# A change to a kernel

A Trainium2 kernel in raw Bass. Each change is traced through the code before it is run; then its result is given, and at the end why.

## The inputs

From the reference program:

~~~python
D_MODEL = 2048
BATCH = 1
SEQ = 256
DEPTH = 1
GRID_W = 64
CTX_LEN = 256
N_MIXERS = 3
N_LAYERS_A = (DEPTH + 2) // N_MIXERS
N_LAYERS_B = (DEPTH + 1) // N_MIXERS
N_LAYERS_C = DEPTH // N_MIXERS
NORM_EPS = 1e-6
ROPE_THETA = 10000.0
SSM_D_INNER = 2 * D_MODEL
SSM_HEAD_DIM = 64
SSM_HEADS = SSM_D_INNER // SSM_HEAD_DIM
SSM_STATE = 128
SSM_GROUPS = 8
SSM_CONV = 3
SSM_CHUNK = 128
SSM_CONV_DIM = SSM_D_INNER + 2 * SSM_GROUPS * SSM_STATE
SSM_IN_DIM = SSM_D_INNER + SSM_CONV_DIM + 2 * SSM_HEADS
HEAD_DIM = 128
WIN_HEADS = D_MODEL // HEAD_DIM
WIN_KV_HEADS = 4
WINDOW = 128
BLOCK = 128
DIFF_HEADS = D_MODEL // (2 * HEAD_DIM)
MOE_GROUPS = 4
MOE_EXPERTS_PER_GROUP = 8
MOE_EXPERTS = MOE_GROUPS * MOE_EXPERTS_PER_GROUP
MOE_TOP_K = 2
MOE_D_FF = D_MODEL // 4
MOE_BLOCK = 128
F32 = jnp.float32
kernel_name = "hybrid_ssd_swa_diffattn_hmoe_dit"
~~~

The reference program's inputs, by name, type and shape:

~~~text
x: float32 [1, 256, 2048]
c: float32 [1, 2048]
ctx: float32 [1, 256, 2048]
c_ctx: float32 [2048]
ada_w: float32 [1, 2048, 12288]
ada_b: float32 [1, 12288]
norm_g: float32 [1, 2, 2048]
ssm_w_in: float32 [1, 2048, 10368]
ssm_conv_w: float32 [1, 3, 6144]
ssm_conv_b: float32 [1, 6144]
ssm_a_log: float32 [1, 2, 64]
ssm_dt_bias: float32 [1, 2, 64]
ssm_d: float32 [1, 64]
ssm_norm_g: float32 [1, 4096]
ssm_w_out: float32 [1, 4096, 2048]
win_w_qkv: float32 [0, 2048, 3072]
win_q_g: float32 [0, 128]
win_k_g: float32 [0, 128]
win_sinks: float32 [0, 16]
win_w_out: float32 [0, 2048, 2048]
diff_w_qkv: float32 [0, 2048, 6144]
diff_q_g: float32 [0, 128]
diff_k_g: float32 [0, 128]
diff_lam: float32 [0, 4, 128]
diff_subln_g: float32 [0, 256]
diff_w_out: float32 [0, 2048, 2048]
moe_w_group: float32 [1, 2048, 4]
moe_b_group: float32 [1, 4]
moe_w_expert: float32 [1, 2048, 32]
moe_b_expert: float32 [1, 32]
moe_w_gate: float32 [1, 32, 2048, 512]
moe_w_up: float32 [1, 32, 2048, 512]
moe_w_down: float32 [1, 32, 512, 2048]
~~~

## The kernel

This version passes the check below. Parts that the changes do not touch are left out, as marked.

~~~python
from contextlib import ExitStack
import numpy as np
import concourse.bass as bass
from concourse import mybir
F32 = mybir.dt.float32
F32R = mybir.dt.float32r
I32 = mybir.dt.int32
U32 = mybir.dt.uint32
ALU = mybir.AluOpType
ACT = mybir.ActivationFunctionType
AX_X = mybir.AxisListType.X
P = 128
EPS = 1e-6
NEG = -1.0e30
CHUNKS = [("B", 0), ("C", 0), ("x", 0), ("z", 0), ("z", 1), ("x", 1), ("z", 2), ("z", 3), ("x", 2), ("x", 3)]
NCH = len(CHUNKS)
CONV_AT = {0: 0, 1: 1, 2: 2, 5: 3, 8: 4, 9: 5}
TURN_AT = {0: 0, 2: 1, 5: 2, 8: 3, 9: 4}
NCONV, NTURN = len(CONV_AT), len(TURN_AT)
TURN_BEFORE = {0: -1, 2: 1, 5: 0, 8: 2, 9: 3}
NADA = 8
ADA_STEP = {0: 0, 1: 1, 2: 2, 3: 3, 5: 4, 6: 5, 7: 6, 8: 7}
LOADS = [("w", 0)] + [t for n in range(NCH - 1) for t in [("w", n + 1)] + ([("a", ADA_STEP[n])] if n in ADA_STEP else [])]
RAW = 3
SLOTS = 64
def build(nc, t):
    D = t["x"].shape[2]
    L = t["x"].shape[1]
    LC = t["ctx"].shape[1]
    T = L + LC
    KC = D // P
    TT = L // P
    DI = t["ssm_norm_g"].shape[1]
    IC = DI // P
    HEADS = t["ssm_d"].shape[1]
    CD = t["ssm_conv_w"].shape[2]
    GN = (CD - DI) // 2
    GROUPS = GN // P
    R = HEADS // GROUPS
    GC = IC // GROUPS
    NG, NE, EPG = t["moe_w_group"].shape[2], t["moe_w_expert"].shape[2], t["moe_w_expert"].shape[2] // t["moe_w_group"].shape[2]
    FF = t["moe_w_gate"].shape[3]
    FC = FF // P
    ROWS = 2 * L
    RPAD = ROWS + SLOTS
# ... lines 46 to 49 left out
    FRONT = ADA1 + 1
    FSLOT = [0, 1, 2, 3, 4, 5, 6] * 2 + [7, 8, 3, 4, 5, 6, 7, 8, 3, 4, 5, 6, 7, 8, 4, 6, 7, 8, 4]
    FNTH = [FSLOT[:pos].count(FSLOT[pos]) for pos in range(len(FSLOT))]
    PRE = RAW * FSLOT.count(0)
    assert len(FSLOT) == FRONT and FSLOT.count(0) == FSLOT.count(1) == FSLOT.count(2)
    BLOCK_PAIRS = [(j, NB1 // 2 + j) for j in range(NB1 // 2)]
    A1_ORDER = [blk for pair in BLOCK_PAIRS for blk in pair]
    DT_POS = 4 * NB1 // 2
    SMALL = 9
    assert PRE % RAW == 0 and len(LOADS) % RAW == 0
    OUT0 = PRE + len(LOADS) * GROUPS
    OTILES = [(nb, q) for nb in range(2) for q in range(GROUPS - 1)] + [(0, GROUPS - 1), (1, GROUPS - 1)]
    OTILES += [(nb, q) for nb in range(2, 4) for q in range(GROUPS)]
    NOT = len(OTILES)
    OLAST = {nb: max(i for i, x in enumerate(OTILES) if x[0] == nb) for nb in range(4)}
    M_END = 1 + NCH * GROUPS + NOT
    M_OUT = 1 + NCH * GROUPS
    HALF = R // 2
    QW = KC // 4
    NQ = 4
    NT = 2 * NQ + FC
    WC = 3 * P
    w_in = t["ssm_w_in"][0].rearrange("(k p) n -> p k n", p=P)
    ada_w = t["ada_w"][0].rearrange("(k p) n -> p k n", p=P)
    def ada_tile(blk, q):
        return ada_w[:, 4 * q:4 * q + 4, bass.ds(512 * blk, 512)]
# ... lines 76 to 80 left out
    def w_in_at(g, n):
        kind, c = CHUNKS[n]
        return {"z": Z0 + 512 * g + P * c, "x": X0 + 512 * g + P * c, "B": B0 + P * g, "C": C0 + P * g}[kind]
    def conv_col(g, n):
        kind, c = CHUNKS[n]
        return {"x": GC * g + c, "B": IC + g, "C": IC + GROUPS + g}[kind]
    with ExitStack() as ctx:
        def sb(name, shape, dt=F32):
            return ctx.enter_context(nc.sbuf_tensor(name, shape, dt))
        def sem(name):
            return ctx.enter_context(nc.semaphore(name))
# ... lines 92 to 107 left out
        arow = sb("arow", [P, 512])
        dcol = sb("dcol", [P, IC])
        dtb = sb("dtb", [P, 1])
        alog = sb("alog", [P, 1])
# ... lines 112 to 118 left out
        KB = 1024
        base = (nc.sbuf_base + 63) // 64 * 64
        ARENA = 197 * KB
        arena = ctx.enter_context(nc.sbuf_tensor("arena", [P, (ARENA + 64) // 4], F32))
        def at(name, kb, shape, dt=F32):
            size = int(np.prod(shape[1:])) * 4
            assert kb * KB + size <= ARENA, name
            return nc.alloc_sbuf_tensor_at(name, shape, dt, offset=base + int(kb * KB))
        hTh = at("hTh", 0, [P, KC, T], F32R)
        hTl = at("hTl", 32, [P, KC, T], F32R)
        raw = at("raw", 64, [P, RAW, D])
        whi = at("whi", 88, [P, 2, D], F32R)
        wlo = at("wlo", 104, [P, 2, D], F32R)
# ... lines 132 to 136 left out
        wts = at("wts", 152, [P, R, WC])
        zs = at("zs", 164, [P, GC, L])
        dx = at("dx", 168, [P, GC, L])
        st = at("st", 172, [P, 2, 512])
        bT = at("bT", 176, [P, L])
# ... lines 142 to 148 left out
        cbm = at("cbm", 192, [P, 2, WC])
        ybuf = at("ybuf", 195, [P, 2, L])
        ylb = at("ylb", 195, [P, 2, L], F32R)
        xrows = at("xrows", 120, [P, 4, D])
        fr = [at(f"fr{i}", kb, [P, D]) for i, kb in enumerate((16, 24, 48, 56, 136, 144))]
        xnT = at("xnT", 152, [P, KC, T])
        prow = at("prow", 184, [P, 3, P])
        sqr0 = at("sqr0", 186, [P, D])
        dtw = at("dtw", 120, [P, 8, T])
        a1rows = at("a1rows", 186, [P, 2, 512])
        cpad = at("cpad", 194, [P, KC, 32])
        drow = at("drow", 196, [P, HEADS])
        yh = at("yh", 0, [P, IC, L], F32R)
        yl = at("yl", 32, [P, IC, L], F32R)
        ysq = at("ysq", 152, [P, 2, L])
        a2c = arow[:, 0:ADA2]
        a2row = arow[0:ADA2, P:2 * P]
        gate_b = at("gate_b", 164, [P, D])
        scale_b = at("scale_b", 172, [P, D])
        shift_b = at("shift_b", 180, [P, D])
        x1 = at("x1", 136, [P, TT, D])
        h2 = at("h2", 120, [P, TT, D])
        sqr1 = at("sqr1", 0, [P, D])
        h2T = at("h2T", 32, [P, KC, L])
        rw = at("rw", 188, [P, KC, NG + NE])
        rbias = at("rbias", 190.5, [P, NG + NE])
# ... lines 175 to 200 left out
        banks = [ctx.enter_context(nc.psum_tensor(f"bank{i}", [P, 512], F32)) for i in range(8)]
        TURN, CBK, STK = banks[3], banks[4], [banks[5], banks[4]]
        ADAK = banks[2]
        ADAC = banks[2][:, 0:16]
        cum_d = nc.dram_tensor("cum_d", (P, L), F32, kind="Internal").ap()
        yh_d = nc.dram_tensor("yh_d", (DI, L), F32, kind="Internal").ap()
        yl_d = nc.dram_tensor("yl_d", (DI, L), F32, kind="Internal").ap()
        mod_d = nc.dram_tensor("mod_d", (ADA2, P), F32, kind="Internal").ap()
# ... lines 209 to 212 left out
        s_const = sem("s_const")
        s_raw = [sem(f"s_raw{i}") for i in range(RAW)]
        s_ptr = sem("s_ptr")
        s_cvec = sem("s_cvec")
# ... lines 217 to 232 left out
        s_wh = sem("s_wh")
# ... lines 234 to 276 left out
        s_yld = [sem(f"s_yld{i}") for i in range(GROUPS)]
        s_ysq = sem("s_ysq")
        s_yss = sem("s_yss")
        s_yt = sem("s_yt")
        s_ysum = sem("s_ysum")
# ... lines 282 to 330 left out
        def a_view(slot):
            return raw[:, slot, :].rearrange("p (k n) -> p k n", k=4)
        def w_view(ring, slot):
            return ring[:, slot, :].rearrange("p (k n) -> p k n", k=KC)
        def front_tile(pos):
            j = FSLOT[pos]
            return raw[:, j, :] if j < RAW else fr[j - RAW][:, :]
        def front_sem(pos):
            j = FSLOT[pos]
            return s_raw[j] if j < RAW else s_fr[j - RAW]
        def raw_of(pos):
            return pos % RAW
        def raw_count(idx3, pos):
            return 16 * (idx3 + pos // RAW + 1)
        POS = {x: i for i, x in enumerate(LOADS)}
        def group_raw(g):
            return PRE // RAW + (len(LOADS) // RAW) * g
        @block.sync
        def _(sp):
            def front_load(pos):
                if pos == DT_POS:
                    src = w_in[:, :, DT0:DT0 + P]
                    dst = front_tile(pos).rearrange("p (k n) -> p k n", k=KC)
                else:
                    a = pos - (pos > DT_POS)
                    src = ada_tile(A1_ORDER[a // 4], a % 4)
                    dst = front_tile(pos).rearrange("p (k n) -> p k n", k=4)
                sp.dma_start(dst, src).then_inc(front_sem(pos), 16)
            def front_free(pos):
                if pos == DT_POS:
                    sp.wait_ge(s_lo, 1)
                    return
                for i in range(4):
                    sp.wait_ge(s_ada[i], pos - (pos > DT_POS) + 1)
# ... lines 365 to 376 left out
            def slot_free(g, pos, first):
                if pos >= RAW:
                    (kind, n), bg = LOADS[pos - RAW], g
                elif not first:
                    (kind, n), bg = LOADS[pos - RAW + len(LOADS)], g - 1
                else:
                    front_free(max(q for q in range(FRONT) if FSLOT[q] == pos))
# ... lines 384 to 389 left out
            def group_loads(g, first=False):
                for pos, (kind, n) in enumerate(LOADS):
                    if first and pos == 0:
                        continue
                    slot_free(g, pos, first)
                    if kind == "w" and CHUNKS[n] == ("z", 0):
                        src = w_in[:, :, bass.ds(g * 256 + g * 256, P)]
                    elif kind == "w":
                        src = w_in[:, :, bass.ds(w_in_at(g, n), P)]
                    else:
                        src = ada_tile(2 * g + (NB1 + n // 4), n % 4)
                    sp.dma_start(a_view(raw_of(pos)) if kind == "a" else w_view(raw, raw_of(pos)), src).then_inc(s_raw[raw_of(pos)], 16)
            group_loads(0, first=True)
            with sp.Fori(1, GROUPS) as g:
                group_loads(g)
            def y_load(g):
                for i in range(2):
                    sp.wait_ge(s_yst[i], 16 * 4 * (g + 1) + 16)
                for src, dst in ((yh_d, yh), (yl_d, yl)):
                    sp.dma_start(dst[:, GC * g:GC * g + GC, :].bitcast(F32),
                                 src[512 * g:512 * g + 512, :].rearrange("(c p) t -> p c t", p=P)).then_inc(s_yld[g], 16)
            for i, (nb, q) in enumerate(OTILES):
                if i < RAW:
                    bk, bn = LOADS[len(LOADS) - RAW + i]
                    if bk == "w":
                        sp.wait_ge(s_lo, NCH * (GROUPS - 1) + bn + 2)
                    else:
                        for c in range(4):
                            sp.wait_ge(s_ada[c], NADA * (GROUPS - 1) + ADA1 + bn + 1)
                else:
                    sp.wait_ge(s_lo, M_OUT + i - RAW + 1)
                sp.dma_start(a_view(raw_of(OUT0 + i)), w_out[:, 4 * q:4 * q + 4, 512 * nb:512 * nb + 512]).then_inc(s_raw[raw_of(OUT0 + i)], 16)
                if i == RAW - 1:
                    sp.wait_ge(s_win, M_OUT)
                    for g in range(GROUPS - 1):
                        y_load(g)
                if i == OLAST[0] - 1:
                    y_load(GROUPS - 1)
                    sp.dma_start(x1[:, :, :], t["x"][0].rearrange("(t p) d -> p t d", p=P)).then_inc(s_xres, 16)
                    sp.dma_start(rw[:, :, 0:NG], t["moe_w_group"][0].rearrange("(k p) n -> p k n", p=P)).then_inc(s_rwl, 16)
                    sp.dma_start(rw[:, :, NG:NG + NE], t["moe_w_expert"][0].rearrange("(k p) n -> p k n", p=P)).then_inc(s_rwl, 16)
                    sp.dma_start(rbias[:, 0:NG], t["moe_b_group"][0].partition_broadcast(P)).then_inc(s_rwl, 16)
                    sp.dma_start(rbias[:, NG:NG + NE], t["moe_b_expert"][0].partition_broadcast(P)).then_inc(s_rwl, 16)
            def up_gate(e, j):
                src, q = (w_gate, w_up)[j % 2], j // 2
                sp.dma_start(wt[j][:, :].rearrange("p (c n) -> p c n", c=QW),
                             src[e, :, QW * q:QW * q + QW, :].rearrange("o p c n -> (o p) c n")).then_inc(s_wt[j], 16)
            def down(e, f):
                sp.dma_start(wt[2 * NQ + f][:, :], w_down[e, :, f:f + 1, :].rearrange("o p f n -> (o p) (f n)")
                             ).then_inc(s_wt[2 * NQ + f], 16)
# ... lines 440 to 472 left out
        def _(pool):
# ... lines 474 to 491 left out
            def load_bc(s, hf):
                for d in range(2):
                    src = cum_d[bass.ds(R * s + (d * HEADS + HALF * hf), HALF), :].rearrange("a b -> (a b)").partition_broadcast(P)
                    dst = bc[:, d * HALF:(d + 1) * HALF, :].rearrange("p a b -> p (a b)")
                    pool.dma_start(dst, src).then_inc(s_bc, 16)
            def bc_other_half(s):
                pool.wait_ge(s_seg, 2 * s + 1)
                pool.wait_ge(s_ebc, 2 * s + 1)
                load_bc(s, 1)
            def y_stores(s):
                for c in range(GC):
                    pool.wait_ge(s_yout, GC * s + c + 1)
                    pool.dma_start(yh_d[bass.ds(512 * s + P * c, P), :], yhb[:, c % 2, :].bitcast(F32)).then_inc(s_yst[c % 2], 16)
                    pool.dma_start(yl_d[bass.ds(512 * s + P * c, P), :], ylb[:, c % 2, :].bitcast(F32)).then_inc(s_yst[c % 2], 16)
            load_bc(0, 0)
            with pool.Fori(0, GROUPS - 1) as s:
# ... lines 508 to 519 left out
            for i, dst in enumerate((gate_b, shift_b, scale_b)):
                pool.dma_start(dst[:, :], mod_d[KC * i:KC * i + KC, :].rearrange("a b -> (a b)").partition_broadcast(P)).then_inc(s_modb, 16)
            for k in range(IC):
                if k % GC == 0:
                    pool.wait_ge(s_yld[k // GC], 32)
                if k > 0:
                    pool.wait_ge(s_yss, k)
                yk = ysq[:, 1 if k == 0 else 0, :]
                pool.tensor_tensor(yk, yh[:, k, :].bitcast(F32), yl[:, k, :].bitcast(F32), ALU.add).then_inc(s_ysum, 1)
                pool.wait_ge(s_ysum, k + 1)
                if k == 0:
# ... lines 531 to 544 left out
        def _(act):
# ... lines 546 to 576 left out
            def round_rows(j):
                for k in range(4 * j, 4 * j + 4):
                    act.wait_ge(s_h, 2 * k + 2)
                    act.activation(hTh[:, k, :], xnT[:, k, :], ACT.Copy).then_inc(s_hh, 1)
            def conv_hi(g, n):
                m = NCH * g + (n + 1)
                pos = POS[("w", n)]
                act.wait_ge(s_raw[raw_of(pos)], raw_count(group_raw(g), pos))
                if not (isinstance(g, int) and g == 0 and n == 0):
                    act.wait_ge(s_wh, m - 1)
                act.activation(whi[:, (n + 1) % 2, :], raw[:, raw_of(pos), :], ACT.Copy).then_inc(s_hi, 1)
            round_rows(0)
# ... lines 589 to 595 left out
            def conv_first(g, n):
                width = T if CHUNKS[n][0] in "Bx" else L
                act.wait_ge(s_win, NCH * g + (n + 2))
                if not (isinstance(g, int) and g == 0 and n < 2):
                    act.wait_ge(s_prod, NCH * g + (n - 1))
                col = conv_col(g, n)
                act.activation(cv[:, n % 2, 0:width], banks[(n + 1) % 2][:, 0:width], ACT.Identity,
                               scale=tapc[:, 1, bass.ds(col, 1)], bias=tapc[:, 3, bass.ds(col, 1)]).then_inc(s_cvA, 1)
# ... lines 604 to 614 left out
            act.activation(dtw[:, 7, 0:LC], dtw[:, 6, L:T], ACT.Exp, scale=-1.0, bias=tot[:, 0:1]).then_inc(s_dw, 1)
            def tanh_of(g, n):
                act.wait_ge(s_drain, NCH * g + (n + 1))
                if CHUNKS[n][0] in "Bx":
                    if not (isinstance(g, int) and (g == 0 and TURN_BEFORE[n] <= 0)):
                        act.wait_ge(s_T, NTURN * g + TURN_BEFORE[n])
                    act.activation(slx[:, n % 2, :], cv[:, n % 2, :], ACT.Tanh).then_inc(s_th, 1)
                else:
                    act.activation(th[:, n % 2, :], cv[:, n % 2, 0:L], ACT.Tanh).then_inc(s_th, 1)
            def out_hi(i):
                nb, q = OTILES[i]
                m = M_OUT + i
                act.wait_ge(s_raw[raw_of(OUT0 + i)], 16 * ((OUT0 + i) // RAW + 1))
                act.wait_ge(s_wh, m - 1)
                act.wait_ge(s_lo, m - 1)
                for j in range(4):
                    last = act.activation(whi[:, m % 2, 512 * j:512 * j + 512], raw[:, raw_of(OUT0 + i), 512 * j:512 * j + 512], ACT.Copy,
                                          scale=ngcol[:, 4 * q + j:4 * q + j + 1])
                last.then_inc(s_hi, 1)
            def turn_store(g, n):
                i = TURN_AT[n]
                act.wait_ge(s_T, NTURN * g + (i + 1))
                if n == 0:
                    act.activation(btok[:, :, :], TURN[:, 0:2 * P].rearrange("p (t n) -> p t n", t=2), ACT.Copy).then_inc(s_Tev, 1)
                else:
                    c = CHUNKS[n][1]
                    act.activation(xtok[:, :, P * c:P * c + P], TURN[:, :].rearrange("p (t n) -> p t n", t=4), ACT.Copy).then_inc(s_Tev, 1)
            def decays(s, hf):
                i = 2 * s + (hf + 1)
                act.wait_ge(s_seg, i)
                act.activation(wts[:, :, :], wts[:, :, :], ACT.Exp).then_inc(s_expw, 1)
                act.wait_ge(s_bc, 32 * i)
                if hf == 1:
                    for h in range(2):
                        act.wait_ge(s_y[h], GC * s + 2)
                act.activation(ce[:, :, :], bc[:, :, :], ACT.Exp).then_inc(s_ebc, 1)
            def steps(g, w, ssd):
                s = g - 1
                for n in range(NCH):
                    if w and n in (4, 9):
                        ada_row(g, n // 9)
                    if w and n + 1 < NCH and not (isinstance(g, int) and g == 0 and n < 2):
                        conv_hi(g, n + 1)
                    if w and n + 1 == NCH:
                        if not (isinstance(g, int) and g == GROUPS - 1):
                            conv_hi(g + 1, 0)
                        else:
                            out_hi(0)
                    if not w:
                        out_hi(n + 1)
                    if ssd and n in (0, 4):
                        decays(s, n // 4)
                    if n > 0 and w:
                        tanh_of(g, n - 1)
                    if n == 0 and ssd:
                        tanh_of(s, NCH - 1)
                    if w and n in CONV_AT:
                        if not (isinstance(g, int) and g == 0 and n == 0):
                            conv_first(g, n)
                    if ssd and n == 0:
                        turn_store(s, 8)
                    if ssd and n == 1:
                        turn_store(s, 9)
                    if ssd and n == 2:
                        act.wait_ge(s_st, s + 1)
                        act.activation(st[:, 0, :], STK[0][:, :], ACT.Copy)
                        act.activation(st[:, 1, :], STK[1][:, :], ACT.Copy).then_inc(s_stev, 1)
                    if w and n in (2, 4, 7):
                        turn_store(g, {2: 0, 4: 2, 7: 5}[n])
            def ada_row(g, j):
                for i in range(4):
                    act.wait_ge(s_ada[i], NADA * g + (ADA1 + 4 * j + 4))
                if not (isinstance(g, int) and g == 0 and j == 0):
                    act.wait_ge(s_asum, 2 * g + j)
                act.activation(arow[:, :], ADAK[:, :], ACT.Copy).then_inc(s_adaev, 1)
# ... lines 690 to 693 left out
            steps(GROUPS, False, True)
            for i in range(NCH + 1, NOT):
                out_hi(i)
            act.wait_ge(s_mean, 2)
# ... lines 698 to 721 left out
            def expert(b):
                for h in range(2):
                    act.wait_ge(s_gu[h], b * NQ + NQ)
                act.activation(gsb[:, :], banks[0][:, :], ACT.Copy).then_inc(s_gc, 1)
                act.wait_ge(s_gt, b + 1)
                act.activation(gtanh[:, :, :], banks[2][:, :].rearrange("p (f h n) -> p f h n", f=FC, h=2)[:, :, 0, :],
                               ACT.Tanh, scale=0.5).then_inc(s_th2, 1)
# ... lines 729 to 732 left out
        def _(dve):
            chained = [0]
            def ch(ins):
                chained[0] += 1
                ins.then_inc(s_v, 1)
                dve.wait_ge(s_v, chained[0])
# ... lines 739 to 759 left out
            def ada_rows(n):
                blk = A1_ORDER[n]
                for i in range(4):
                    dve.wait_ge(s_ada[i], 4 * n + 4)
                if n >= 2:
                    dve.wait_ge(s_a1T, n - 1)
                dve.tensor_copy(a1rows[:, n % 2, :], banks[5 + n % 2][:, :]).then_inc(s_a1e, 1)
# ... lines 767 to 783 left out
            def rest(k):
                dve.wait_ge(s_hh, k + 1)
                dve.tensor_tensor(hTl[:, k, :], xnT[:, k, :], hTh[:, k, :].bitcast(F32), ALU.subtract).then_inc(s_hl, 1)
# ... lines 787 to 792 left out
            def lo(m, slot, raw_tile, free=True):
                dve.wait_ge(s_hi, m + 1)
                if free:
                    dve.wait_ge(s_win, m - 1)
                dve.tensor_tensor(wlo[:, slot, :], raw_tile, whi[:, slot, :].bitcast(F32), ALU.subtract).then_inc(s_lo, 1)
            def out_lo(i):
                nb, q = OTILES[i]
                m = M_OUT + i
                dve.wait_ge(s_hi, m + 1)
                dve.wait_ge(s_win, m - 1)
                for j in range(4):
                    cols = slice(512 * j, 512 * j + 512)
                    last = dve.scalar_tensor_tensor(wlo[:, m % 2, cols], raw[:, raw_of(OUT0 + i), cols], ngcol[:, 4 * q + j:4 * q + j + 1],
                                                    whi[:, m % 2, cols].bitcast(F32), ALU.mult, ALU.subtract)
                last.then_inc(s_lo, 1)
            def conv_lo(g, n):
                lo(NCH * g + (n + 1), (n + 1) % 2, raw[:, raw_of(POS[("w", n)]), :],
                   free=not (isinstance(g, int) and g == 0 and n == 0))
# ... lines 811 to 820 left out
            conv_lo(0, 1)
            def store(g, n):
                kind, c = CHUNKS[n]
                dve.wait_ge(s_th, NCH * g + (n + 1))
                if kind == "C":
                    if not (isinstance(g, int) and g == 0):
                        dve.wait_ge(s_cb, g)
                    dst, w = cT[:, :], L
                elif kind == "z":
                    dst, w = zs[:, c, :], L
                else:
                    dst, w = slx[:, n % 2, :], T
                src = dst if kind in "Bx" else th[:, n % 2, :]
                dve.scalar_tensor_tensor(dst, src, 1.0, cv[:, n % 2, 0:w], ALU.add, ALU.mult).then_inc(s_prod, 1)
                if kind == "B":
                    if not (isinstance(g, int) and g == 0):
                        dve.wait_ge(s_cb, g)
                    dve.wait_ge(s_prod, NCH * g + (n + 1))
                    dve.tensor_copy(bT[:, :], slx[:, n % 2, 0:L]).then_inc(s_bT, 1)
            def skip_term(g, n):
                c = CHUNKS[n][1]
                dve.wait_ge(s_prod, NCH * g + (n + 1))
                dve.tensor_scalar(dx[:, c, :], slx[:, n % 2, 0:L], dcol[:, bass.ds(GC * g + c, 1)], None, ALU.mult).then_inc(s_dx, 1)
            def differences(s, hf):
                i = 2 * s + (hf + 1)
                dve.wait_ge(s_bc, 32 * i)
                if hf == 1:
                    for h in range(2):
                        dve.wait_ge(s_y[h], GC * s + 2)
                for d in range(2):
                    for r in range(HALF):
                        q = d * HALF + r
                        j0, j1 = (tokg[:, 2 + j, d, HALF * hf + r:HALF * hf + r + 1] for j in range(2))
                        if d == 0:
                            a, b = (0, 2 * P, 0, L), (2 * P, WC, P, L)
                        else:
                            a, b = (0, P, 0, P), (P, WC, 0, L)
                        for (o0, o1, i0, i1), cj in ((a, j0), (b, j1)):
                            last = dve.tensor_scalar(wts[:, q, o0:o1], bc[:, q, i0:i1], cj, 0.0, ALU.subtract, ALU.min)
                last.then_inc(s_seg, 1)
            def weights(s, hf):
                i = 2 * s + (hf + 1)
                dve.wait_ge(s_expw, i)
                dve.wait_ge(s_cbm, s + 1)
                for d in range(2):
                    w = wts[:, d * HALF:(d + 1) * HALF, :]
                    last = dve.tensor_tensor(w, w, cbm[:, d:d + 1, :].broadcast_to([P, HALF, WC]), ALU.mult)
                last.then_inc(s_wts, 1)
                dve.wait_ge(s_ebc, i)
                dve.wait_ge(s_ct2, s + 1)
                dve.tensor_tensor(ce[:, :, :], ce[:, :, :], cT2[:, :].unsqueeze(1).broadcast_to([P, R, L]), ALU.mult).then_inc(s_ce, 1)
            def scaled_x(s):
                dve.wait_ge(s_Tev, NTURN * s + NTURN)
                dve.wait_ge(s_tg, s + 1)
                def by(k, d):
                    return tokg[:, k:k + 2, d, :].unsqueeze(3).broadcast_to([P, 2, R, 64])
                def heads(v):
                    return v.rearrange("p t (r e) -> p t r e", r=R)
                lat, con = heads(xtok[:, 0:2, :]), heads(xtok[:, 2:4, :])
                dve.tensor_tensor(heads(xdtf[:, :, :]), lat, by(0, 0), ALU.mult)
                dve.tensor_tensor(heads(xwf[:, :, :]), con, by(4, 0), ALU.mult)
                dve.tensor_tensor(lat, lat, by(0, 1), ALU.mult)
                dve.tensor_tensor(con, con, by(4, 1), ALU.mult).then_inc(s_xd, 1)
            def finish(s, c):
                for h in range(2):
                    dve.wait_ge(s_y[h], GC * s + (c + 1))
                dve.wait_ge(s_dx, GC * s + (c + 1))
                dve.wait_ge(s_yst[c % 2], 64 * s + (32 * (c // 2) + 16))
                dve.tensor_tensor(ybuf[:, c % 2, :], banks[6 + c % 2][:, 0:L], dx[:, c, :], ALU.add).then_inc(s_fin1, 1)
                dve.wait_ge(s_fin1, GC * s + (c + 1))
                dve.tensor_tensor(ybuf[:, c % 2, :], ybuf[:, c % 2, :], zs[:, c, :], ALU.mult).then_inc(s_fin2, 1)
                dve.wait_ge(s_fin2, GC * s + (c + 1))
                dve.tensor_copy(yhb[:, c % 2, :], ybuf[:, c % 2, :]).then_inc(s_fin3, 1)
                dve.wait_ge(s_fin3, GC * s + (c + 1))
                dve.tensor_tensor(ylb[:, c % 2, :], ybuf[:, c % 2, :], yhb[:, c % 2, :].bitcast(F32), ALU.subtract).then_inc(s_yout, 1)
            def masked(g):
                dve.wait_ge(s_cb, g + 1)
                c0, c1 = CBK[:, 0:L], CBK[:, L:2 * L]
                dve.tensor_tensor(cbm[:, 0, 0:P], c0[:, 0:P], tri_up[:, :], ALU.mult)
                dve.tensor_copy(cbm[:, 0, P:2 * P], c0[:, P:L])
                dve.tensor_tensor(cbm[:, 0, 2 * P:WC], c1[:, P:L], tri_up[:, :], ALU.mult)
                dve.tensor_tensor(cbm[:, 1, 0:P], c0[:, 0:P], tri_lo[:, :], ALU.mult)
                dve.tensor_copy(cbm[:, 1, P:2 * P], c1[:, 0:P])
                dve.tensor_tensor(cbm[:, 1, 2 * P:WC], c1[:, P:L], tri_lo[:, :], ALU.mult).then_inc(s_cbm, 1)
# ... lines 905 to 922 left out
            X, E, U, LN, SP_, LA, CUM, WX = range(8)
# ... lines 924 to 950 left out
            def dt_columns():
                dve.wait_ge(s_dtT, 1)
                tk = tokm[:, :, :, :].rearrange("p a d h -> p (a d h)")
                dve.tensor_copy(tk[:, 0:512], banks[4][:, :])
                dve.tensor_copy(tk[:, 512:768], banks[5][:, 0:256]).then_inc(s_tokm, 1)
                dve.wait_ge(s_tokm, 1)
            def steps(g, w, ssd):
                s = g - 1
                for n in range(NCH):
                    if w and n + 1 < NCH and not (isinstance(g, int) and g == 0 and n < 2):
                        conv_lo(g, n + 1)
                    if w and n + 1 == NCH:
                        if not (isinstance(g, int) and g == GROUPS - 1):
                            conv_lo(g + 1, 0)
                        else:
                            out_lo(0)
                    if not w:
                        out_lo(n + 1)
                    if not w and n == 1:
                        dve.wait_ge(s_ads, 2 * GROUPS)
                        dve.tensor_copy(a2c, adab[:, ADA1:ADA1 + ADA2]).then_inc(s_a2, 1)
                        dve.wait_ge(s_a2, 1)
                        dve.scalar_tensor_tensor(a2c[:, 2 * KC:3 * KC], a2c[:, 2 * KC:3 * KC], 1.0, g1col, ALU.add, ALU.mult).then_inc(s_a2, 1)
                    if not w and n == 3:
                        dve.wait_ge(s_a2T, 1)
                        dve.tensor_copy(a2row, ADAK[0:ADA2, 0:P]).then_inc(s_a2r, 1)
                    if w and n == 5:
                        ada_columns(g, 0)
                    if ssd and n == 0:
                        dve.tensor_copy(tokg[:, :, :, :], tokm[:, :, :, bass.ds(R * s, R)]).then_inc(s_tg, 1)
                        dve.wait_ge(s_prod, NCH * s + 2)
                        dve.tensor_copy(cT2[:, :], cT[:, :]).then_inc(s_ct2, 1)
                        dve.wait_ge(s_tg, s + 1)
                        differences(s, 0)
                    if ssd and n == 4:
                        finish(s, 0)
                        finish(s, 1)
                        differences(s, 1)
                    if ssd and n == 7:
                        finish(s, 2)
                        finish(s, 3)
                    if ssd and n == 0:
                        store(s, NCH - 1)
                        skip_term(s, 8)
                    if w and n > 0:
                        store(g, n - 1)
                    if ssd and n == 1:
                        skip_term(s, 9)
                    if w and n == 4:
                        skip_term(g, 2)
                    if w and n == 7:
                        skip_term(g, 5)
                    if ssd and n in (1, 5):
                        weights(s, n // 5)
                    if w and n == 8:
                        masked(g)
                    if w and not (isinstance(g, int) and g == 0 and n == 0):
                        drain(g, n)
                    if isinstance(g, int) and g == 0 and n == 2:
                        dt_columns()
                    if w and n == 9:
                        ada_columns(g, 1)
                    if ssd and n == 1:
                        scaled_x(s)
            def ada_columns(g, j):
                dve.wait_ge(s_asum, 2 * g + (j + 1))
                col = packs[:, 0, bass.ds(GROUPS * g + (ADA1 + 4 * j), 4)]
                dve.tensor_tensor(col, ADAC[:, 8 * j:8 * j + 8:2], col, ALU.add).then_inc(s_ads, 1)
            dve.wait_ge(s_const, 6)
            steps(0, True, False)
            with dve.Fori(1, GROUPS - 1) as g:
                steps(g, True, True)
            steps(GROUPS - 1, True, True)
            steps(GROUPS, False, True)
            def leave(nb):
                dve.wait_ge(s_win, M_OUT + OLAST[nb] + 1)
                for tt in range(TT):
                    dve.tensor_tensor(h2[:, tt, 512 * nb:512 * nb + 512], banks[2 * nb + tt][:, :], gate_b[:, 512 * nb:512 * nb + 512],
                                      ALU.mult).then_inc(s_x1a, 1)
            def residual(nb, tt):
                cols = slice(512 * nb, 512 * nb + 512)
                dve.scalar_tensor_tensor(x1[:, tt, cols], h2[:, tt, cols], rstd[:, 4 + tt:5 + tt], x1[:, tt, cols],
                                         ALU.mult, ALU.add).then_inc(s_x1, 1)
            for i in range(NCH + 1, NOT):
                out_lo(i)
                if i == OLAST[0] + 2:
                    dve.wait_ge(s_modb, 48)
                for nb in range(3):
                    if i == OLAST[nb] + 2:
                        leave(nb)
            dve.wait_ge(s_yt, 1)
            dve.tensor_scalar(ssq[:, 0:2], banks[0][:, 0:2], 1.0 / DI, EPS, ALU.mult, ALU.add).then_inc(s_mean, 1)
            dve.wait_ge(s_rms, 2)
            dve.reciprocal(rstd[:, 4:6], rms[:, 4:6]).then_inc(s_rstd, 1)
            dve.wait_ge(s_rstd, 2)
            dve.wait_ge(s_x1a, 6)
# ... lines 1047 to 1147 left out
            def rows_of(start):
                dve.tensor_copy(xe[:, :, :], xgT[:, :, bass.ds(start, SLOTS)]).then_inc(s_xe, 1)
# ... lines 1150 to 1157 left out
            def tables():
                dve.wait_ge(s_tbl, 1)
                for tt in range(TT):
                    ch(dve.tensor_copy(tokrow[:, :, P * tt:P * tt + P], banks[(1, 3)[tt]][:, :].rearrange("p (i n) -> p i n", i=4)))
                ch(dve.tensor_scalar(slot[:, :], banks[6][:, 0:P], pslot[:, 1:2], None, ALU.add))
                ch(dve.tensor_tensor(wpair[:, 0, 0:P], slot[:, :], banks[6][:, P:2 * P], ALU.is_lt))
                ch(dve.scalar_tensor_tensor(slot[:, :], slot[:, :], 1.0, wpair[:, 0, 0:P], ALU.add, ALU.mult))
                ch(dve.tensor_scalar(slot[:, :], slot[:, :], -1.0, None, ALU.add))
            def add_rows(b, tt):
                for nb in range(4):
                    cols = slice(512 * nb, 512 * nb + 512)
                    dve.wait_ge(s_cm[nb % 2], b * (2 * TT) + (2 * tt + nb // 2 + 1))
                    dve.tensor_tensor(x1[:, tt, cols], x1[:, tt, cols], banks[(1, 3, 6, 7)[nb]][:, :], ALU.add).then_inc(s_acc2, 1)
# ... lines 1171 to 1204 left out
        def _(pe):
# ... lines 1206 to 1210 left out
            def ada_block(n):
                if n >= 2:
                    pe.wait_ge(s_a1e, n - 1)
                for q in range(4):
                    a = 4 * n + q
                    pos = a + (a >= DT_POS)
                    pe.wait_ge(front_sem(pos), 16 * (FNTH[pos] + 1))
                    for i in range(4):
                        k = 4 * q + i
                        pe.matmul(banks[5 + n % 2][32 * i:32 * i + 32, :], cpad[:, k, :], front_tile(pos)[:, 512 * i:512 * i + 512],
                                  start=(q == 0), stop=(q == 3), tile_position=(0, 32 * i)).then_inc(s_ada[i], 1)
            def ada_turn(n):
                blk = A1_ORDER[n]
                pe.wait_ge(s_a1e, n + 1)
                for j in range(4):
                    a = 4 * blk + j
                    last = pe.matmul(ADAK[:, 2 * a:2 * a + 2], a1rows[:, n % 2, P * j:P * j + P], sel[:, :], start=True, stop=True)
                last.then_inc(s_a1T, 1)
            def dt_part(j):
                wh, wl = w_view(whi, 0), w_view(wlo, 0)
                pe.wait_ge(s_lo, 1)
                for k in range(4 * j, 4 * j + 4):
                    pe.wait_ge(s_hl, k + 1)
                    pe.matmul(banks[0][:, :], wh[:, k, :], hTh[:, k, :], start=(k == 0), stop=False)
                    last = pe.matmul(banks[0][:, :], wh[:, k, :], hTl[:, k, :], start=False, stop=False)
                    if k == KC - 1:
                        last.then_inc(s_wh, 1)
                    last = pe.matmul(banks[0][:, :], wl[:, k, :], hTh[:, k, :], start=False, stop=(k == KC - 1))
                if j == len(BLOCK_PAIRS) - 1:
                    last.then_inc(s_win, 1)
# ... lines 1241 to 1251 left out
            def b_part(j):
                wh, wl = w_view(whi, 1), w_view(wlo, 1)
                pe.wait_ge(s_lo, 2)
                for k in range(4 * j, 4 * j + 4):
                    pe.matmul(banks[1][:, :], wh[:, k, :], hTh[:, k, :], start=(k == 0), stop=False)
                    last = pe.matmul(banks[1][:, :], wh[:, k, :], hTl[:, k, :], start=False, stop=False)
                    if k == KC - 1:
                        last.then_inc(s_wh, 1)
                    last = pe.matmul(banks[1][:, :], wl[:, k, :], hTh[:, k, :], start=False, stop=(k == KC - 1))
                if j == len(BLOCK_PAIRS) - 1:
                    last.then_inc(s_win, 1)
# ... lines 1263 to 1270 left out
            def project(bank, slot, width, inc, m):
                wh, wl = w_view(whi, slot), w_view(wlo, slot)
                for k in range(KC):
                    pe.matmul(bank[:, 0:width], wh[:, k, :], hTh[:, k, 0:width], start=(k == 0), stop=False)
                    last = pe.matmul(bank[:, 0:width], wh[:, k, :], hTl[:, k, 0:width], start=False, stop=False)
                last.then_inc(s_wh, 1)
                pe.wait_ge(s_lo, m + 1)
                for k in range(KC):
                    last = pe.matmul(bank[:, 0:width], wl[:, k, :], hTh[:, k, 0:width], start=False, stop=(k == KC - 1))
                last.then_inc(inc, 1)
            def dt_turn():
                pe.wait_ge(s_dec, 1)
                for i, (q, a) in enumerate(((4, 0), (4, P), (6, 0), (6, P))):
                    pe.transpose(banks[4][:, P * i:P * i + P], dtw[:, q, a:a + P], ident[:, :])
                for i in range(2):
                    last = pe.transpose(banks[5][:, P * i:P * i + P], dtw[:, 7, P * i:P * i + P], ident[:, :])
                last.then_inc(s_dtT, 1)
            def turn(g, n):
                i = NTURN * g + TURN_AT[n]
                pe.wait_ge(s_prod, NCH * g + (n + 1))
                if not (isinstance(g, int) and g == 0 and n == 0):
                    pe.wait_ge(s_Tev, i)
                if n == 0:
                    tiles = [(0, L), (1, L + P)]
                else:
                    tiles = [(q, P * q) for q in range(4)]
                for q, a in tiles:
                    last = pe.transpose(TURN[:, P * q:P * q + P], slx[:, n % 2, a:a + P], ident[:, :])
                last.then_inc(s_T, 1)
            def states(s):
                pe.wait_ge(s_xd, s + 1)
                pe.wait_ge(s_cbm, s + 1)
                for d in range(2):
                    for j in range(2):
                        rhs = xwf[:, j, :] if d == 0 else xtok[:, 2 + j, :]
                        last = pe.matmul(STK[d][:, :], btok[:, j, :], rhs, start=(j == 0), stop=(j == 1))
                last.then_inc(s_st, 1)
            def y_chunk(s, c):
# ... lines 1309 to 1312 left out
                if c >= 2:
                    pe.wait_ge(s_fin1, GC * s + (c - 1))
                heads = []
                for h in range(2):
# ... lines 1317 to 1329 left out
            def c_times_b(g):
                pe.wait_ge(s_bT, g + 1)
                pe.wait_ge(s_prod, NCH * g + 2)
                if isinstance(g, int) and g == 0:
                    pe.wait_ge(s_tokm, 1)
                else:
                    pe.wait_ge(s_stev, g)
                for j in range(2):
                    last = pe.matmul(CBK[:, L * j:L * j + L], bT[:, P * j:P * j + P], cT[:, :], start=True, stop=True)
                last.then_inc(s_cb, 1)
            def ada_tile_sum(g, j):
                pos = POS[("a", j)]
                pe.wait_ge(s_raw[raw_of(pos)], raw_count(group_raw(g), pos))
                if j % 4 == 0:
                    if isinstance(g, int) and g == 0 and j == 0:
                        pe.wait_ge(s_azero, 1)
                    else:
                        pe.wait_ge(s_ads, 2 * g + j // 4)
                for i in range(4):
                    pe.matmul(ADAK[32 * i:32 * i + 2, :], cvec[:, 4 * (j % 4) + i, :], a_view(raw_of(pos))[:, i, :],
                              start=(j % 4 == 0), stop=(j % 4 == 3), tile_position=(0, 32 * i)).then_inc(s_ada[i], 1)
            def ada_columns(g, j):
                pe.wait_ge(s_adaev, 2 * g + (j + 1))
                for i in range(4):
                    last = pe.matmul(ADAC[:, 8 * j + 2 * i:8 * j + 2 * i + 2], arow[:, P * i:P * i + P], sel[:, :], start=True, stop=True)
                last.then_inc(s_asum, 1)
            def out_tile(i):
                nb, q = OTILES[i]
                m = M_OUT + i
                if q == 0:
                    pe.wait_ge((s_drain, s_a2r, s_stev, s_fin1)[nb], (NCH * GROUPS, 1, GROUPS, IC)[nb])
                if q == 0 and nb == 1:
                    pe.wait_ge(s_Tev, NTURN * GROUPS)
                pe.wait_ge(s_yld[q], 32)
                pe.wait_ge(s_hi, m + 1)
                for a, ring in ((yh, whi), (yl, whi), (yh, wlo)):
                    if ring is wlo:
                        last.then_inc(s_wh, 1)
                        pe.wait_ge(s_lo, m + 1)
                    for j in range(4):
# ... lines 1370 to 1373 left out
                last.then_inc(s_win, 1)
            def steps(g, w, ssd):
                s = g - 1
                for n in range(NCH):
# ... lines 1378 to 1414 left out
            for i in range(NCH, NOT):
                out_tile(i)
                if i == NOT - 3:
                    pe.wait_ge(s_yss, IC)
                    pe.wait_ge(s_x1a, 2)
                    for tt in range(TT):
# ... lines 1421 to 1458 left out
            def combine(b, tt):
                pe.wait_ge(s_gTb, b * 2)
                pe.wait_ge(s_osb, b * 2)
                for nb in range(4):
                    rows = slice(SLOTS * (nb % 2), SLOTS * (nb % 2) + SLOTS)
                    pe.wait_ge(s_acc2, b * (4 * TT) + (4 * tt + nb + 1))
                    pe.matmul(banks[(1, 3, 6, 7)[nb]][:, :], gTb[rows, P * tt:P * tt + P], osb[rows, nb // 2, :],
                              start=True, stop=True).then_inc(s_cm[nb % 2], 1)
# ... lines 1467 to 1510 left out
_USED = ["x", "c", "ctx", "c_ctx", "ada_w", "ada_b", "norm_g", "ssm_w_in", "ssm_conv_w", "ssm_conv_b", "ssm_a_log",
         "ssm_dt_bias", "ssm_d", "ssm_norm_g", "ssm_w_out", "moe_w_group", "moe_b_group", "moe_w_expert", "moe_b_expert",
         "moe_w_gate", "moe_w_up", "moe_w_down"]
def kernel(**inputs):
# ... lines 1515 to 1520 left out
    for name in _USED:
        a = _np.ascontiguousarray(inputs[name])
        arrays[f"in_{name}"] = a
        t[name] = nc.dram_tensor(f"in_{name}", a.shape, _mybir.dt.from_np(a.dtype), kind="ExternalInput").ap()
    shape = _np.shape(inputs["x"])
    t["out"] = nc.dram_tensor("out_0", shape, _mybir.dt.float32, kind="ExternalOutput").ap()
# ... lines 1527 to 1530 left out
~~~

## The check

Each version is built for the chip and then run in the instruction-level simulator with its race detector on. The run must end, and the outputs must be finite and agree with the reference within bounds. A version can fail by a data race, a semaphore race, a deadlock, NaN or inf, wrong values, a read of memory that it has not written, or a refusal by the build. The simulator fills memory that was never written with NaN and refuses most reads of bytes that still belong to an earlier tile.

## Change 1, to the kernel above

~~~diff
--- before.py
+++ after.py
@@ -158,8 +158,8 @@
         a1rows = at("a1rows", 186, [P, 2, 512])
         cpad = at("cpad", 194, [P, KC, 32])
         drow = at("drow", 196, [P, HEADS])
-        yh = at("yh", 0, [P, IC, L], F32R)
-        yl = at("yl", 32, [P, IC, L], F32R)
+        yh = at("yh", 32, [P, IC, L], F32R)
+        yl = at("yl", 0, [P, IC, L], F32R)
         ysq = at("ysq", 152, [P, 2, L])
         a2c = arow[:, 0:ADA2]
         a2row = arow[0:ADA2, P:2 * P]
@@ -402,12 +402,12 @@
             group_loads(0, first=True)
             with sp.Fori(1, GROUPS) as g:
                 group_loads(g)
-            def y_load(g):
+            def y_load(g, part):
                 for i in range(2):
                     sp.wait_ge(s_yst[i], 16 * 4 * (g + 1) + 16)
-                for src, dst in ((yh_d, yh), (yl_d, yl)):
-                    sp.dma_start(dst[:, GC * g:GC * g + GC, :].bitcast(F32),
-                                 src[512 * g:512 * g + 512, :].rearrange("(c p) t -> p c t", p=P)).then_inc(s_yld[g], 16)
+                src, dst = ((yh_d, yh), (yl_d, yl))[part]
+                sp.dma_start(dst[:, GC * g:GC * g + GC, :].bitcast(F32),
+                             src[512 * g:512 * g + 512, :].rearrange("(c p) t -> p c t", p=P)).then_inc(s_yld[g], 16)
             for i, (nb, q) in enumerate(OTILES):
                 if i < RAW:
                     bk, bn = LOADS[len(LOADS) - RAW + i]
@@ -420,11 +420,17 @@
                     sp.wait_ge(s_lo, M_OUT + i - RAW + 1)
                 sp.dma_start(a_view(raw_of(OUT0 + i)), w_out[:, 4 * q:4 * q + 4, 512 * nb:512 * nb + 512]).then_inc(s_raw[raw_of(OUT0 + i)], 16)
                 if i == RAW - 1:
+                    sp.wait_ge(s_wh, M_OUT)
+                    y_load(0, 0)
                     sp.wait_ge(s_win, M_OUT)
-                    for g in range(GROUPS - 1):
-                        y_load(g)
+                    y_load(0, 1)
+                if RAW - 1 <= i < RAW + GROUPS - 3:
+                    for g in ((1, 2) if i == RAW - 1 else (i - RAW + 3,)):
+                        y_load(g, 0)
+                        y_load(g, 1)
                 if i == OLAST[0] - 1:
-                    y_load(GROUPS - 1)
+                    y_load(GROUPS - 1, 0)
+                    y_load(GROUPS - 1, 1)
                     sp.dma_start(x1[:, :, :], t["x"][0].rearrange("(t p) d -> p t d", p=P)).then_inc(s_xres, 16)
                     sp.dma_start(rw[:, :, 0:NG], t["moe_w_group"][0].rearrange("(k p) n -> p k n", p=P)).then_inc(s_rwl, 16)
                     sp.dma_start(rw[:, :, NG:NG + NE], t["moe_w_expert"][0].rearrange("(k p) n -> p k n", p=P)).then_inc(s_rwl, 16)
@@ -660,18 +666,21 @@
                             conv_hi(g + 1, 0)
                         else:
                             out_hi(0)
+                    if not w and n == 0:
+                        tanh_of(s, NCH - 1)
+                        turn_store(s, 8)
                     if not w:
                         out_hi(n + 1)
                     if ssd and n in (0, 4):
                         decays(s, n // 4)
                     if n > 0 and w:
                         tanh_of(g, n - 1)
-                    if n == 0 and ssd:
+                    if n == 0 and ssd and w:
                         tanh_of(s, NCH - 1)
                     if w and n in CONV_AT:
                         if not (isinstance(g, int) and g == 0 and n == 0):
                             conv_first(g, n)
-                    if ssd and n == 0:
+                    if ssd and n == 0 and w:
                         turn_store(s, 8)
                     if ssd and n == 1:
                         turn_store(s, 9)
@@ -964,8 +973,8 @@
                             conv_lo(g + 1, 0)
                         else:
                             out_lo(0)
-                    if not w:
-                        out_lo(n + 1)
+                    if not w and n > 0:
+                        out_lo(n)
                     if not w and n == 1:
                         dve.wait_ge(s_ads, 2 * GROUPS)
                         dve.tensor_copy(a2c, adab[:, ADA1:ADA1 + ADA2]).then_inc(s_a2, 1)
@@ -974,8 +983,8 @@
                     if not w and n == 3:
                         dve.wait_ge(s_a2T, 1)
                         dve.tensor_copy(a2row, ADAK[0:ADA2, 0:P]).then_inc(s_a2r, 1)
-                    if w and n == 5:
-                        ada_columns(g, 0)
+                    if not w and n == 0:
+                        store(s, NCH - 1)
                     if ssd and n == 0:
                         dve.tensor_copy(tokg[:, :, :, :], tokm[:, :, :, bass.ds(R * s, R)]).then_inc(s_tg, 1)
                         dve.wait_ge(s_prod, NCH * s + 2)
@@ -985,12 +994,16 @@
                     if ssd and n == 4:
                         finish(s, 0)
                         finish(s, 1)
+                    if w and n == 4:
+                        ada_columns(g, 0)
+                    if ssd and n == 4:
                         differences(s, 1)
                     if ssd and n == 7:
                         finish(s, 2)
                         finish(s, 3)
                     if ssd and n == 0:
-                        store(s, NCH - 1)
+                        if w:
+                            store(s, NCH - 1)
                         skip_term(s, 8)
                     if w and n > 0:
                         store(g, n - 1)
@@ -1000,6 +1013,8 @@
                         skip_term(g, 2)
                     if w and n == 7:
                         skip_term(g, 5)
+                    if not w and n == 1:
+                        scaled_x(s)
                     if ssd and n in (1, 5):
                         weights(s, n // 5)
                     if w and n == 8:
@@ -1010,7 +1025,7 @@
                         dt_columns()
                     if w and n == 9:
                         ada_columns(g, 1)
-                    if ssd and n == 1:
+                    if ssd and w and n == 1:
                         scaled_x(s)
             def ada_columns(g, j):
                 dve.wait_ge(s_asum, 2 * g + (j + 1))
@@ -1031,7 +1046,7 @@
                 cols = slice(512 * nb, 512 * nb + 512)
                 dve.scalar_tensor_tensor(x1[:, tt, cols], h2[:, tt, cols], rstd[:, 4 + tt:5 + tt], x1[:, tt, cols],
                                          ALU.mult, ALU.add).then_inc(s_x1, 1)
-            for i in range(NCH + 1, NOT):
+            for i in range(NCH, NOT):
                 out_lo(i)
                 if i == OLAST[0] + 2:
                     dve.wait_ge(s_modb, 48)
~~~

### Trace

1. Hunks in the diff's order.
 - Layout: `yh` moves to 32 KB, `yl` to 0.
 - `y_load(g, part)`: one DMA per call, each adding 16 to `s_yld[g]`.
 - SP out-tile loop: at `i == RAW - 1` it waits `s_wh` and then `s_win`; the other y loads are spread over a range of `i`; the load at `OLAST[0] - 1` becomes two calls.
 - Scalar tail: `tanh_of(s, 9)` and `turn_store(s, 8)` go ahead of `out_hi(1)`.
 - Vector tail: `out_lo(n)` replaces `out_lo(n + 1)`, none at n = 0; `store(s, 9)` is earlier; `scaled_x` goes ahead of `weights`; the later loop starts at `NCH`.
 - Vector main: `ada_columns(g, 0)` moves from n = 5 to n = 4, between the two finishes and `differences(s, 1)`.

2. Sizes. D = 2048, L = LC = 256, T = 512, KC = 16, DI = 4096, IC = 32. CD = 4096 + 2·8·128 = 6144, GN = 1024, GROUPS = 8, GC = 4. NCH = 10. LOADS has 10 + 8 = 18 entries, RAW = 3, M_OUT = 1 + 80 = 81.

3. Layout swap. `hTh` is 16·512·4 = 32 KB at 0..32, `hTl` covers 32..64. `yh` and `yl` are 32·256·4 = 32 KB each, so `yh` covers `hTl` exactly and `yl` covers `hTh`. Is `hTl` free when `yh` group 0 lands? In `project` the last `hTl` matmul carries `last.then_inc(s_wh, 1)`; with the dt projection's own increment, the 81st belongs to the last input projection. `sp.wait_ge(s_wh, M_OUT)` therefore follows every `hTl` read, since the Trainium skill's tensor engine page says matmuls complete in program order. The `hTh` reads end with `s_win`, and `sp.wait_ge(s_win, M_OUT)` precedes `y_load(0, 1)`. Every later load follows both waits. Closed. The later overlays `sqr1` (0..8) and `h2T` (32..48) swap which of the two they cover; their writers are not printed in full.

4. Scalar and Vector tail. `tanh_of(7, 9)` waits `s_drain` 80, produced in `steps(7)`. `store(7, 9)` waits `s_th` 80. `turn_store(7, 8)` waits `s_T` 39, whose transpose needs `s_prod` 79, from `store(7, 8)` at n = 9 of `steps(7)`. None of these needs out tile 1, so moving them ahead of `out_hi(1)` makes no cycle in the printed lines. `s_prod` still rises in the same order, because chunk 9 follows chunk 8.

5. `out_lo` shift. `out_lo(0)` is at the end of `steps(7)`, n = 1..9 gives tiles 1 to 9, and the later loop starts at 10. Each tile appears once. `out_hi(2)` at n = 1 waits `s_lo` 82, which is `out_lo(0)`; `out_hi(3)` at n = 2 waits 83, which is `out_lo(1)` at Vector n = 1. `out_lo(7)` waits `s_win` 87, tiles 0 to 5. This closes for these engines; where the transposes and `y_chunk` sit in the PE's `steps` is left out.

6. `scaled_x(7)` before `weights(7, 0)`: it needs `s_Tev` 40, from `turn_store(7, 9)` at Scalar n = 1, behind `out_hi(2)`, whose waits are met by tile 0. `out_lo(1)` comes before it on Vector. `weights` waits only on `s_expw`, `s_cbm`, `s_ebc` and `s_ct2`, and still runs after. No printed cycle.

7. `ada_columns(g, 0)` at n = 4 waits `s_asum` 2g + 1. Scalar's `ada_row(g, 0)` runs at the start of its own n = 4, and `conv_lo(g, 5)` has been issued before the wait on Vector. The PE position is left out, but nothing printed makes `s_asum` depend on what now follows on Vector.

8. SP loop, by hand. The condition is `RAW - 1 <= i < RAW + GROUPS - 3`, so 2 <= i < 8. At i = 2, g = 0 is loaded, then (1, 2). For other i, g = `i - RAW + 3` = i. So i = 3 loads 3, 4 loads 4, 5 loads 5, 6 loads 6, and i = 7 loads g = 7. Is group 7 meant to be loaded there? The separate branch `if i == OLAST[0] - 1` also calls `y_load(GROUPS - 1, 0)` and `(…, 1)`.

9. OTILES: indices 0..6 are (0, 0..6), 7..13 are (1, 0..6), 14 is (0, 7), 15 is (1, 7). OLAST[0] = 14, so the branch fires at i = 13. Group 7 is fetched at i = 7 and again at i = 13, both into `yh[:, 28:32, :]` and `yl[:, 28:32, :]`. `s_yld[7]` receives four increments of 16, total 64, where the waits ask for 32.

10. Does SP block for ever at i = 7? It waits `s_yst` ≥ 64·8 + 16 = 528, the stores of group 7. Those need `finish(7, 3)` at Vector n = 7. Before it, `out_lo(7)` needs tile 7, whose DMA is issued ahead of the y load in the same trip. `differences(7, 1)`, `decays(7, 1)` and `weights(7, 1)` are at n = 4 and 5. Scalar blocks at `out_hi(8)` (its n = 7) with no SSD work due after it. A cycle would need `y_chunk(7, 2)` or `(7, 3)` behind PE tile 8; that position is left out, so a deadlock is not shown.

11. Is the second load of group 7 ordered against the first? SP at i = 13 has waited on `s_lo` ≥ 81 + 13 − 3 + 1 = 92, that is `out_lo(10)`, and on `s_yst`. SP never waits `s_yld[7]`. Tiles 0 to 13 use q ≤ 6, so the progress behind `s_lo` does not include a wait on `s_yld[7]`. The DMA page of the Trainium skill says two DMAs on one queue are not ordered in their writes. So the second pair writes the bytes of the first pair with no wait on `s_yld[7]` between.

12. Readers. `out_tile(14)` waits `s_yld[7]` ≥ 32, already met by the first pair, then reads `yh[:, 28:32, :]`. Tile 14 is issued on SP after the second pair. Pool at k = 28 likewise waits 32 and reads both buffers. The Pool read overlaps an unordered DMA write. The values are the same bytes, so numbers would survive, but the accesses are unordered.

13. Weighing. The layout swap closes on `s_wh`/`s_win` 81, and the tail reordering shows no printed cycle. The duplicated fetch of group 7 exists on every schedule, because the bound admits i = 7. The forecast is a data race on `yh`/`yl` columns 28..31, with a semaphore ambiguity on `s_yld[7]` second and a hang at i = 7 third.

Verdict before the run: it fails with a data race (chance of passing: 8 in 100).

### Result

The version failed with a data race.

~~~text
RaceCondition: Single-core race (core 0)
READ(yh_88) without proper synchronization with prior op WRITE(yh_88) that updates s_yld7 to 48, but this READ only waited on s_yld7 >= 32. The prior op is SDMA packets on HWDGE queue of SP (qSPDynamicHW) engines 0,1,2,3,4,5,6,7,8,9,10,11,12,13,14,15 (#209 on engine 0).
Prior Instruction I-616 :  SP DMACopy wait:S[s_yst1]>=528 out=[dt.float32@yh_88_set+7168:[[8192, 128], [256, 4], [1, 256]]] in=[dt.float32@yh_d_set+917504:[[256, 128], [32768, 4], [1, 256]]] queue=qSPDynamicHW mode=Copy oob_is_err=True cce_op=AluOpType.bypass single_packet=False ant_dge_precooked=True  update:S[s_yld7]+=16
Current Instruction I-1120 :  PL TensorTensor wait:S[s_yss]>=28 out=[dt.float32@ysq_90_set:[[512, 128], [1, 256]]] in=[dt.float32@yh_88_set+7168:[[8192, 128], [1, 256]], dt.float32@yl_89_set+7168:[[8192, 128], [1, 256]]] op=AluOpType.add  update:S[s_ysum]++1
~~~

## Trying a fix

Steps 8, 9, 11 and 12 found it. Prior I-616 is the second `yh` load of group 7, taking `s_yld7` to 48; current I-1120 is Pool's k = 28 read (offset 7168 = 28·256), which waited only for 32. The repair drops the fetch at i = 7.

~~~diff
--- before.py
+++ after.py
@@ -425,5 +425,5 @@
                     sp.wait_ge(s_win, M_OUT)
                     y_load(0, 1)
-                if RAW - 1 <= i < RAW + GROUPS - 3:
+                if RAW - 1 <= i < RAW + GROUPS - 4:
                     for g in ((1, 2) if i == RAW - 1 else (i - RAW + 3,)):
                         y_load(g, 0)
~~~

The range becomes 2 <= i < 7: groups 0, 1 and 2 load at i = 2, groups 3 to 6 at their own i, and group 7 only at i = 13. Each `s_yld[g]` then ends at exactly 32, which every reader awaits. The early wait for 528 at i = 7 goes too. What remains is a fault hidden until now, in the left-out writers of `sqr1` and `h2T` over the swapped `yl` and `yh`, or in the later tail; that is the smaller weight. Chance of passing: 88 in 100.

The patched version passed the check.

The patched version passes, which confirms the forecast for the simulator; it was not run on a chip. The shorter range removes the fetch of group 7 at i = 7, so it cures the fault and adds no wait. It gives up no intended part: groups 1 and 2 still load at i = 2, groups 3 to 6 stay spread over the trips i = 3 to 6, and group 7 keeps its load at i = 13. No other printed range shows the slip. The layout swap and the tail reordering passed together but were not tested alone.

## Why change 1 failed

A wait for a count orders a read after those writes whose increments it counts, and a wait for 32 does not count the increment to 48. The message supplies this half. The other half is the order the other way round: a write whose increment the wait did not count is safe when it is ordered after the read. The second fetch of group 7 was not ordered after Pool's read. Before the change, `for g in range(GROUPS - 1)` left group 7 to its own branch, so 32 covered both writes.

Harm on a chip is unclear. The reload carries the same bytes, but the DMA page of the Trainium skill warns that two DMAs in flight on one semaphore can fill a count before the earlier has landed. That needs the i = 7 pair to be still in flight at i = 13.

The trace in hindsight. The forecast was right. Steps 8 and 9 decided it, and step 12 named the Pool read that the message reports.

A claim in step 6 is false: it says `out_hi(2)` has "waits are met by tile 0", yet it also waits on `s_raw` for tile 2's own load.

Step 11's "SP never waits `s_yld[7]`" rests partly on left-out SP lines. Steps 4, 5, 7 and 10 leave PE positions open.

The message shows no hang at i = 7. The semaphore ambiguity named second was not reported, and the patched version issues group 7 once. For the simulator, the pass bears out the layout swap and the tail reordering as a whole, not each alone.

To carry over. When a batch of loads is spread over loop trips while a separate branch keeps the last one, run the range's last trip by hand and compare the total semaphore increments with the count that readers wait for.
